# A change to a kernel

A Trainium2 kernel in raw Bass for eight cores. Each change is traced through the code before it is run; then its result is given, and at the end why.

## The inputs

From the reference program:

~~~python
D_MODEL = 1024
BATCH = 4
SEQ = 8192
DEPTH = 1
HEAD_DIM = 64
ATTN_HEADS = 8
KV_HEADS = 2
Q_PER_KV = ATTN_HEADS // KV_HEADS
WINDOW = 128
BLOCK = 128
ATTN_WIDTH = ATTN_HEADS * HEAD_DIM
KV_WIDTH = KV_HEADS * HEAD_DIM
POOL_WINDOWS = (2, 4, 8, 16)
POOL_GROUPS = len(POOL_WINDOWS)
POOL_WIDTH = D_MODEL - ATTN_WIDTH
POOL_GROUP_DIM = POOL_WIDTH // POOL_GROUPS
MIX_WIDTH = ATTN_WIDTH + POOL_WIDTH
IN_WIDTH = ATTN_WIDTH + 2 * KV_WIDTH + POOL_WIDTH
D_FF = ((8 * D_MODEL // 3 + 127) // 128) * 128
N_MOD = 9
ALPHA = (2.0 * DEPTH) ** 0.25
BETA = (8.0 * DEPTH) ** -0.25
LN_EPS = 1e-5
NEG_INF = -1e30
kernel_name = "hybrid_swa_sink_pool_macaron_deepnorm_adaln"
def setup_inputs(seed: int = 0) -> dict:
    key = jax.random.key(seed)
    ks = jax.random.split(key, 24)
    L, D, F = DEPTH, D_MODEL, D_FF
    nrm = lambda k, shape, s: jax.random.normal(k, shape, jnp.float32) * s
    col_scale = jnp.concatenate([
        jnp.ones((ATTN_WIDTH + KV_WIDTH,), jnp.float32),
        jnp.full((KV_WIDTH + POOL_WIDTH,), BETA, jnp.float32)])
    return {
        "x": nrm(ks[0], (BATCH, SEQ, D), 1.0),
        "c": nrm(ks[1], (BATCH, D), 1.0),
        "w_ada": nrm(ks[2], (L, D, N_MOD * D), 0.5 * D ** -0.5),
        "b_ada": nrm(ks[3], (L, N_MOD * D), 0.02),
        "ffn1_w_gate": nrm(ks[4], (L, D, F), D ** -0.5),
        "ffn1_w_up": nrm(ks[5], (L, D, F), BETA * D ** -0.5),
        "ffn1_w_down": nrm(ks[6], (L, F, D), BETA * F ** -0.5),
        "ln1_g": 1.0 + nrm(ks[7], (L, D), 0.02),
        "ln1_b": nrm(ks[8], (L, D), 0.02),
        "w_in": nrm(ks[9], (L, D, IN_WIDTH), D ** -0.5) * col_scale,
        "attn_sinks": nrm(ks[10], (L, ATTN_HEADS), 0.5),
        "pool_w_mix": nrm(ks[11], (L, POOL_GROUPS, POOL_GROUP_DIM, POOL_GROUP_DIM), POOL_GROUP_DIM ** -0.5),
        "pool_scale": 1.0 + nrm(ks[12], (L, POOL_WIDTH), 0.1),
        "w_out": nrm(ks[13], (L, MIX_WIDTH, D), BETA * MIX_WIDTH ** -0.5),
        "ln2_g": 1.0 + nrm(ks[14], (L, D), 0.02),
        "ln2_b": nrm(ks[15], (L, D), 0.02),
        "ffn2_w_gate": nrm(ks[16], (L, D, F), D ** -0.5),
        "ffn2_w_up": nrm(ks[17], (L, D, F), BETA * D ** -0.5),
        "ffn2_w_down": nrm(ks[18], (L, F, D), BETA * F ** -0.5),
        "ln3_g": 1.0 + nrm(ks[19], (L, D), 0.02),
        "ln3_b": nrm(ks[20], (L, D), 0.02),
    }
~~~

## The kernel

This version passes the check below. Parts that the changes do not touch are left out, as marked.

~~~python
import numpy as np
import ml_dtypes
from collections import deque
from contextlib import ExitStack
import concourse.bass as bass
import concourse.mybir as mybir
from concourse.bass_utils import run_bass_kernel_spmd
F32 = mybir.dt.float32
BF16 = mybir.dt.bfloat16
ALU = mybir.AluOpType
AF = mybir.ActivationFunctionType
D = 1024
FF = 2816
NFC = 22
SEQ = 8192
NOWN = 32
NBLK = 33
TOK_OWN = 4096
ALPHA = 2.0 ** 0.25
LN_EPS = 1e-5
EPS_POST = LN_EPS / (ALPHA * ALPHA)
POOL_WINDOWS = (2, 4, 8, 16)
ENG = ("pe", "act", "dve", "pool", "sp")
PG = 2048
NPAGE = 33
GSC = (0.5 / ALPHA, 1.0 / ALPHA, 0.5 / ALPHA)
class Buf:
    def __init__(self, name):
        self.name = name
        self.last_w = None
        self.readers = {}
        self.overlaps = []
def tie(a, b):
    a.overlaps.append(b)
    b.overlaps.append(a)
class Prog:
    def __init__(self, nc, es):
        self.nc = nc
        self.es = es
        self.sems = {e: es.enter_context(nc.semaphore("s_" + e)) for e in ENG}
        self.cnt = {e: 0 for e in ENG}
        self.dcnt = {}
        self.q = {e: [] for e in ENG}
        self.waited = {e: {} for e in ENG}
    def sem(self, name):
        self.sems[name] = self.es.enter_context(self.nc.semaphore(name))
        self.dcnt[name] = 0
        return name
    def op(self, eng, fn, reads=(), writes=(), dma=None, waits=()):
        need = {}
        def add(ev):
            if ev is not None and need.get(ev[0], 0) < ev[1]:
                need[ev[0]] = ev[1]
        for b in reads:
            add(b.last_w)
        for b in writes:
            for o in [b] + b.overlaps:
                add(o.last_w)
                for ev in o.readers.items():
                    add(ev)
        for ev in waits:
            add(ev)
        wl = []
        for k, v in need.items():
            if k == eng == "pe":
                continue
            if self.waited[eng].get(k, 0) >= v:
                continue
            self.waited[eng][k] = v
            wl.append((k, v))
        if dma is not None:
            self.dcnt[dma] += 16
            ev = (dma, self.dcnt[dma])
        else:
            self.cnt[eng] += 1
            ev = (eng, self.cnt[eng])
        self.q[eng].append((wl, fn, ev))
        for b in reads:
            if b.readers.get(ev[0], 0) < ev[1]:
                b.readers[ev[0]] = ev[1]
        for b in writes:
            b.last_w = ev
            b.readers = {}
        return ev
    def flush(self, block):
        qs, sems = self.q, self.sems
        def mk(eng):
            def body(e):
                for wl, fn, ev in qs[eng]:
                    for k, v in wl:
                        e.wait_ge(sems[k], v)
                    fn(e).then_inc(sems[ev[0]], 1 if ev[0] in ENG else 16)
            return body
# ... lines 94 to 98 left out
class Ring:
    def __init__(self, P, name, tiles):
        self.t = tiles
        self.B = [Buf(f"{name}{i}") for i in range(len(tiles))]
        self.ld = [P.sem(f"l_{name}{i}") for i in range(len(tiles))]
        self.st = [P.sem(f"t_{name}{i}") for i in range(len(tiles))]
        self.free = deque(range(len(tiles)))
class Banks:
    def __init__(self):
        self.busy = [False] * 8
        self.stamp = [0] * 8
        self.clock = 0
        self.B = [Buf(f"ps{i}") for i in range(8)]
# ... lines 112 to 125 left out
    def free(self, b, n):
        self.clock += 1
        for i in range(b, b + n):
            self.busy[i] = False
            self.stamp[i] = self.clock
def build_program():
    nc = bass.Bass("TRN2", target_bir_lowering=False)
    def din(name, shape, dt=F32):
        return nc.dram_tensor(name, list(shape), dt, kind="ExternalInput").ap()
    x_c = din("x_c", [NBLK, 128, D])
# ... lines 136 to 149 left out
    out_c = nc.dram_tensor("out_c", [NOWN, 128, D], F32, kind="ExternalOutput").ap()
    scr_x1 = nc.dram_tensor("scr_x1", [NBLK, 128, D], F32).ap()
    scr_x2 = nc.dram_tensor("scr_x2", [NOWN, 128, D], F32).ap()
    scr_n = [nc.dram_tensor(f"scr_n{i}", [NBLK, 128, D], BF16).ap() for i in range(3)]
    scr_g = [nc.dram_tensor(f"scr_g{i}", [1, D], F32).ap() for i in range(3)]
    with ExitStack() as es:
        P = Prog(nc, es)
        def sb(name, shape, dt=F32):
            return es.enter_context(nc.sbuf_tensor("t_" + name, list(shape), dt))
        W = sb("W", [128, NPAGE * PG], BF16)
# ... lines 160 to 162 left out
        xs_t = [sb(f"xs{i}", [128, D]) for i in range(5)]
# ... lines 164 to 175 left out
        ss = sb("ss", [128, 4, 4])
        stt = sb("stt", [128, 8, 2, 6])
        mhalf = sb("mhalf", [128, 1])
# ... lines 179 to 181 left out
        ps = es.enter_context(nc.psum_tensor("ps", [128, 8, 512], F32))
        aT = aTt[:].rearrange("p (f n) -> p f n", n=512)
        n_t = [nn[:, i * D:(i + 1) * D] for i in range(3)]
# ... lines 185 to 188 left out
        xs = Ring(P, "xs", xs_t)
        nr = Ring(P, "n", n_t)
        s_na = [P.sem(f"d_na{i}") for i in range(3)]
        s_nn = P.sem("d_nn")
# ... lines 193 to 199 left out
        B_ss = [Buf(f"ss{i}") for i in range(4)]
# ... lines 201 to 205 left out
        def bp(b, n=1):
            return bk.B[b:b + n]
        def pair(b):
            return ps[:, b:b + 2, :].rearrange("p a n -> p (a n)")
        B_x1 = [Buf(f"x1_{i}") for i in range(NBLK)]
        B_n = [[Buf(f"n{a}_{i}") for i in range(NBLK)] for a in range(3)]
        B_x2 = [Buf(f"x2_{i}") for i in range(NOWN)]
        B_none, B_ones = Buf("none"), Buf("ones")
        LNP = [(lng0, B_lng, s_lng, lnb0, B_lnb, s_lnb), (crow, B_crow, s_crow, gate, B_gate, s_gate),
               (lng0, B_lng, s_lng, lnb0, B_lnb, s_lnb)]
        AO = 5120
# ... lines 217 to 228 left out
        def region(name, lo, hi):
            b = Buf(name)
            for f in range(NFC):
                if f * 512 < hi and lo < (f + 1) * 512:
                    tie(b, B_aT[f])
            return b
        def inpage(name, *pages):
            b = Buf(name)
            for p in pages:
                tie(b, B_page[p])
            return b
# ... lines 240 to 261 left out
        H = [hT[:], aTt[:, 0:4096].rearrange("p (k n) -> p k n", n=512), n_t[2].rearrange("p (k n) -> p k n", n=128)]
        B_H = [[Buf(f"hT{i}") for i in range(8)], [region(f"hB{i}", i * 512, (i + 1) * 512) for i in range(8)], [nr.B[2]] * 8]
        s_H = [[P.sem(f"d_h{i}{q}") for q in range(2)] for i in range(3)]
        lanes = {"post": deque(), "pre": deque(), "w": deque()}
        def tick(n=1):
            for _ in range(n):
                for q in lanes.values():
                    while q:
                        try:
                            next(q[0])
                            break
                        except StopIteration:
                            q.popleft()
        def finish_lane(*names):
            while any(lanes[k] for k in names):
                tick()
        def take(ring):
            while not ring.free:
                tick()
            return ring.free.popleft()
        def gtake(ring):
            while not ring.free:
                yield
            return ring.free.popleft()
        ctr = {"sg": 0, "pre": 0, "post": 0}
        def nxt(k, n):
            v = ctr[k] % n
            ctr[k] += 1
            return v
        def stat_slot(lane):
            return nxt(lane, 4) + (4 if lane == "pre" else 0)
        def load(dst, src, buf, sem, eng="sp", reads=(), waits=()):
            return P.op(eng, lambda e: e.dma_start(out=dst, in_=src), reads=reads, writes=[buf], dma=sem, waits=waits)
        def load_ln(i, both=(0, 1)):
            g, Bg, sg_, b, Bb, sb_ = LNP[i]
            if 0 in both:
                load(g[:], lng_d[i].partition_broadcast(128), Bg, sg_)
            if 1 in both:
                load(b[:], lnb_d[i].partition_broadcast(128), Bb, sb_)
        def gu_page(f, fc):
            return fc if f == 0 else (11 + fc if fc < 8 else 14 + fc if fc < 19 else fc)
        def dn_page(f, fc):
            return 22 + fc // 2 if f == 0 else fc // 2
        def dn_off(f, fc):
            return (22 * PG if f == 0 else 0) + fc * D
        def cast_gu(f, fc, waits=()):
            p = gu_page(f, fc)
            P.op("pool", lambda e: e.dma_start(out=W[:, p * PG:(p + 1) * PG], in_=wgu_d[f][fc]), writes=[B_page[p]],
                 dma=s_page[p], waits=waits)
        def cast_dn(f, i):
            p = dn_page(f, 2 * i)
            P.op("pool", lambda e: e.dma_start(out=W[:, p * PG:(p + 1) * PG].rearrange("p (c n) -> p c n", n=D),
                                               in_=wdn_d[f][2 * i:2 * i + 2].rearrange("c p n -> p c n")),
                 writes=[B_page[p]], dma=s_page[p])
        def xs_load(src, B_src, waits=()):
            k = yield from gtake(xs)
            load(xs_t[k][:], src, xs.B[k], xs.ld[k], reads=[B_src], waits=waits)
            return k
        def dot(v, Bs, j):
            r, kk = divmod(j, 8)
            P.op("dve", lambda e: e.scalar_tensor_tensor(out=v, in0=v, scalar=1.0, in1=crow[:], op0=ALU.mult,
                                                         op1=ALU.mult, accum_out=msc[:, r, kk:kk + 1]),
                 reads=Bs + [B_crow], writes=Bs + [B_msc[r]])
            if kk == 7:
                mod_bias(r)
        def gate_out(i):
            r = 3 * i + 2
            P.op("dve", lambda e: e.tensor_scalar_mul(out=gsq[:, 0:8], in0=msc[:, r, :], scalar1=GSC[i]),
                 reads=[B_msc[r]], writes=[B_gsq])
            P.op("dve", lambda e: e.transpose(out=gsT[:], in_=gsq[:]), reads=[B_gsq], writes=[B_gsT])
            to = scr_g[i].rearrange("o (k q j) -> (o k) q j", q=4, j=32)
            for q in range(4):
                ev = P.op("sp", lambda e, q=q: e.dma_start(out=to[:, q, :], in_=gsT[32 * q:32 * q + 8, :]), reads=[B_gsT], dma=s_scg)
            B_scg[i].last_w = ev
        def mod_bias(r):
            if r % 3 == 2:
                P.op("dve", lambda e: e.tensor_tensor(out=msc[:, r, :], in0=msc[:, r, :], in1=bcol[:, r, :], op=ALU.add),
                     reads=[B_const, B_msc[r]], writes=[B_msc[r]])
                gate_out(r // 3)
            else:
                P.op("dve", lambda e: e.scalar_tensor_tensor(out=msc[:, r, :], in0=msc[:, r, :], scalar=float(r % 3),
                                                             in1=bcol[:, r, :], op0=ALU.add, op1=ALU.add),
                     reads=[B_const, B_msc[r]], writes=[B_msc[r]])
        def staged(items, use, ahead=2, rest=0, waits=()):
            pend = deque()
            for i, (src, B_src) in enumerate(items):
                k = yield from xs_load(src, B_src, waits if i == 0 else ())
                pend.append((k, i))
                yield
                if len(pend) > ahead:
                    k, j = pend.popleft()
                    use(k, j)
                    yield
                for _ in range(rest):
                    yield
            while pend:
                k, j = pend.popleft()
                use(k, j)
                yield
        def mods(lo, hi, ahead, rest=0):
            def use(k, i):
                dot(xs_t[k][:], [xs.B[k]], lo + i)
                xs.free.append(k)
            yield from staged([(adaT[j], B_none) for j in range(lo, hi)], use, ahead, rest)
        def load_gate(i, dst, buf, sem):
            load(dst, scr_g[i].partition_broadcast(128), buf, sem, reads=[B_scg[i]])
        def fold_out():
            kg = yield from gtake(xs)
            load_gate(1, xs_t[kg][:], xs.B[kg], xs.ld[kg])
            kw = yield from gtake(xs)
            load(xs_t[kw][:, 0:512], wmixT_d, xs.B[kw], xs.ld[kw])
            yield
            yield
            for g in range(4):
                P.op("dve", lambda e, g=g: e.tensor_scalar_mul(out=xs_t[kw][:, g * 128:(g + 1) * 128],
                                                               in0=xs_t[kw][:, g * 128:(g + 1) * 128], scalar1=small[:, 4 + g:5 + g]),
                     reads=[xs.B[kw], B_const], writes=[xs.B[kw]])
            yield
            def use(k, c):
                if c >= 4:
                    P.op("dve", lambda e: e.tensor_tensor(out=wo_v[:, c - 4, :], in0=xs_t[k][:], in1=xs_t[kg][:], op=ALU.mult),
                         reads=[xs.B[k], xs.B[kg]], writes=[B_page[5 + (c - 4) // 2]])
                else:
                    b = bk.get(2)
                    def mm(e):
                        for h in range(2):
                            ins = e.matmul(ps[:, b + h, :], lhsT=xs_t[kw][:, c * 128:(c + 1) * 128],
                                           rhs=xs_t[k][:, h * 512:(h + 1) * 512], start=True, stop=True)
                        return ins
                    P.op("pe", mm, reads=[xs.B[k], xs.B[kw]], writes=bp(b, 2))
                    P.op("dve", lambda e: e.tensor_tensor(out=wo_v[:, 4 + c, :], in0=pair(b), in1=xs_t[kg][:], op=ALU.mult),
                         reads=bp(b, 2) + [xs.B[kg]], writes=[B_page[7 + c // 2]])
                    bk.free(b, 2)
                    if c == 3:
                        xs.free.append(kw)
                if c == 7:
                    xs.free.append(kg)
                xs.free.append(k)
            yield from staged([(w_out_d[(c + 4) % 8], B_none) for c in range(8)], use, 1)
        def stats(src, B_src, s):
            for h in range(2):
                P.op("dve", lambda e, h=h: e.bn_stats(out=stt[:, s, h, :], in_=src[:, h * 512:(h + 1) * 512]), reads=[B_src], writes=[B_st[s]])
        def finish_stats(s, eps):
            P.op("dve", lambda e: e.bn_aggr(out=mv[:, s, :], in_=stt[:, s, :, :].rearrange("p a s -> p (a s)")), reads=[B_st[s]], writes=[B_st[s]])
            P.op("dve", lambda e: e.tensor_scalar_add(out=rs[:, s, 0:1], in0=mv[:, s, 1:2], scalar1=eps), reads=[B_st[s]], writes=[B_st[s]])
            P.op("pool", lambda e: e.tensor_tensor(out=rs[:, s, 1:2], in0=rs[:, s, 0:1], in1=mhalf[:], op=ALU.pow),
                 reads=[B_st[s], B_ones], writes=[B_rs[s]])
        def normalize(dst, B_dst, src, B_src, s):
            P.op("dve", lambda e: e.tensor_scalar(out=dst, in0=src, scalar1=mv[:, s, 0:1], scalar2=rs[:, s, 1:2], op0=ALU.subtract, op1=ALU.mult),
                 reads=[B_src, B_st[s], B_rs[s]], writes=[B_dst])
        def store(dst, B_dst, ring, k, eng="pool"):
            P.op(eng, lambda e: e.dma_start(out=dst, in_=ring.t[k] if ring is nr else ring.t[k][:]), reads=[ring.B[k]], writes=[B_dst],
                 dma=(ring.st if eng == "pool" else s_na)[k])
        def load_hT(a, blks, hb, rows=None):
            nb = len(blks)
            src = scr_n[a][blks[0]:blks[0] + nb].rearrange("b p d -> (b p) d")
            for q in range(2):
                P.op("sp", lambda e, q=q: e.dma_start_transpose(out=H[hb][:, 4 * q:4 * q + 4, 0:nb * 128], in_=src[:, q * 512:(q + 1) * 512]),
                     reads=[B_n[a][b] for b in blks], writes=B_H[hb][4 * q:4 * q + 4], dma=s_H[hb][q])
        def modulate(mi, hb, nb, engs):
            for kc in range(8):
                sc, sh = msc[:, 3 * mi + 1, kc:kc + 1], msc[:, 3 * mi, kc:kc + 1]
                v = H[hb][:, kc, 0:nb * 128]
                rd = [B_H[hb][kc], B_msc[3 * mi], B_msc[3 * mi + 1]]
                if engs[kc] == "d":
                    P.op("dve", lambda e, v=v, sc=sc, sh=sh: e.tensor_scalar(out=v, in0=v, scalar1=sc, scalar2=sh, op0=ALU.mult, op1=ALU.add),
                         reads=rd, writes=[B_H[hb][kc]])
                else:
                    P.op("act", lambda e, v=v, sc=sc, sh=sh: e.activation(out=v, in_=v, func=AF.Identity, scale=sc, bias=sh),
                         reads=rd, writes=[B_H[hb][kc]])
        def pre_gen(f, blks, done, waits=()):
            a = 2 * f
            pend, stq = deque(), deque()
            def use(k, i):
                s = stat_slot("pre")
                stats(xs_t[k], xs.B[k], s)
                finish_stats(s, LN_EPS)
                pend.append((k, s, blks[i]))
            def norm():
                k, s, blk = pend.popleft()
                kn = yield from gtake(nr)
                normalize(n_t[kn], nr.B[kn], xs_t[k][:], xs.B[k], s)
                xs.free.append(k)
                yield
                yield
                store(scr_n[a][blk], B_n[a][blk], nr, kn, "act")
                nr.free.append(kn)
                done.append(blk)
            src = [(x_c[b], B_none) if f == 0 else (scr_x2[b], B_x2[b]) for b in blks]
            for _ in staged(src, use, 1, waits=waits):
                yield
                if pend:
                    yield from norm()
            while pend:
                yield from norm()
        outs = []
        def post_gen(f, k, blk):
            r, B = xs_t[k], xs.B[k]
            lg, Bg, _, lb, Bb, _ = LNP[2 * f]
            s = stat_slot("post")
            stats(r, B, s)
            yield
            finish_stats(s, EPS_POST)
            P.op("dve", lambda e: e.scalar_tensor_tensor(out=r[:], in0=r[:], scalar=mv[:, s, 0:1], in1=lg[:], op0=ALU.subtract, op1=ALU.mult),
                 reads=[B, B_st[s], Bg], writes=[B])
            yield
            P.op("dve", lambda e: e.scalar_tensor_tensor(out=r[:], in0=r[:], scalar=rs[:, s, 1:2], in1=lb[:], op0=ALU.mult, op1=ALU.add),
                 reads=[B, B_rs[s], Bb], writes=[B])
            if f == 1:
                store(out_c[blk], B_none, xs, k)
                outs.append((xs.st[k], P.dcnt[xs.st[k]]))
                xs.free.append(k)
                return
            store(scr_x1[blk], B_x1[blk], xs, k)
            yield
            s2 = stat_slot("post")
            stats(r, B, s2)
            yield
            finish_stats(s2, LN_EPS)
            kn = yield from gtake(nr)
            yield
            normalize(n_t[kn], nr.B[kn], r[:], B, s2)
            store(scr_n[1][blk], B_n[1][blk], nr, kn)
            xs.free.append(k)
            nr.free.append(kn)
        def gateup(f, fc, T, split=False):
            b = bk.get(2)
            pg = gu_page(f, fc)
            def mm(e, kcs=range(8)):
                for kc in kcs:
                    for gu in range(2):
                        o = pg * PG + gu * 1024 + kc * 128
                        ins = e.matmul(ps[:, b + gu, 0:T], lhsT=W[:, o:o + 128], rhs=hT[:, kc, 0:T], start=(kc == 0), stop=(kc == 7))
                return ins
            def mg(e):
                for gu in range(2):
                    for kc in range(8):
                        o = pg * PG + gu * 1024 + kc * 128
                        ins = e.matmul(ps[:, b + gu, 0:T], lhsT=W[:, o:o + 128], rhs=hT[:, kc, 0:T], start=(kc == 0), stop=(kc == 7))
                return ins
            if split:
                for kc in range(8):
                    P.op("pe", lambda e, kc=kc: mm(e, [kc]), reads=[B_page[pg], B_H[0][kc]], writes=bp(b, 2))
            else:
                P.op("pe", mg, reads=[B_page[pg]] + B_H[0], writes=bp(b, 2))
            i = nxt("sg", 2)
            P.op("act", lambda e: e.activation(out=sgt[:, i, 0:T], in_=ps[:, b, 0:T], func=AF.Silu), reads=bp(b), writes=[B_sg[i]])
            P.op("dve", lambda e: e.tensor_tensor(out=aT[:, fc, 0:T], in0=ps[:, b + 1, 0:T], in1=sgt[:, i, 0:T], op=ALU.mult),
                 reads=bp(b + 1) + [B_sg[i]], writes=[B_aT[fc]])
            bk.free(b, 2)
        def down_mm(f, b, h, bank, lo, hi):
            def mm(e):
                for fc in range(lo, hi):
                    o = dn_off(f, fc) + h * 512
                    ins = e.matmul(ps[:, bank, :], lhsT=aT[:, fc, b * 128:(b + 1) * 128], rhs=W[:, o:o + 512],
                                   start=(fc == 0), stop=(fc == NFC - 1))
                return ins
            P.op("pe", mm, reads=B_aT[lo:hi] + [B_page[p] for p in sorted({dn_page(f, fc) for fc in range(lo, hi)})], writes=bp(bank))
        def fetch(f, b):
            src, B_src = (x_c, [B_none] * NBLK) if f == 0 else (scr_x2, B_x2)
            k = take(xs)
            load(xs_t[k][:], src[b], xs.B[k], xs.ld[k], reads=[B_src[b]])
            return k
        def gated(bank, h):
            P.op("dve", lambda e: e.tensor_tensor(out=ps[:, bank, :], in0=ps[:, bank, :], in1=gate[:, h * 512:(h + 1) * 512], op=ALU.mult),
                 reads=bp(bank) + [B_gate], writes=bp(bank))
        def residual(f, k, bank, blk):
            P.op("dve", lambda e: e.tensor_tensor(out=xs_t[k][:], in0=pair(bank), in1=xs_t[k][:], op=ALU.add),
                 reads=bp(bank, 2) + [xs.B[k]], writes=[xs.B[k]])
            bk.free(bank, 2)
            lanes["post"].append(post_gen(f, k, blk))
        def ffn(f, tiles, g_hook, d_hook, fc0=0):
            for t, blks in enumerate(tiles):
                nb = len(blks)
                last = t + 1 == len(tiles)
                first = f == 0 and t == 0
                ready = []
                for fc in range(fc0 if t == 0 else 0, NFC):
                    gateup(f, fc, nb * 128, first and fc == 0)
                    if fc == (10 if first else max(5, fc0)) and not last:
                        lanes["pre"].append(pre_gen(f, tiles[t + 1], ready, [(s_page[13], 16)] if first else ()))
                    g_hook(t, fc)
                    tick(2)
                if first:
                    finish_lane("pre")
                    load_hT(0, tiles[1], 0)
                    modulate(0, 0, 4, "aaaaaaaa")
                    bs = [bk.get(2) for _ in range(4)]
                    for i in range(NFC // 2):
                        for b in range(4):
                            for h in range(2):
                                down_mm(0, b, h, bs[b] + h, 2 * i, 2 * i + 2)
                    ys = []
                    for b in range(4):
                        k = take(xs)
                        P.op("act", lambda e, k=k, b=b: e.activation(out=xs_t[k][:], in_=pair(bs[b]), func=AF.Copy), reads=bp(bs[b], 2),
                             writes=[xs.B[k]])
                        bk.free(bs[b], 2)
                        ys.append(k)
                    lanes["w"].append(first_gate(ys, blks))
                    continue
                if not last:
                    while len(ready) < len(tiles[t + 1]):
                        tick()
                xk = [fetch(f, blks[0])]
                for b in range(nb):
                    bank = bk.get(2)
                    if b == 0:
                        down_mm(f, b, 0, bank, 0, 20)
                        down_mm(f, b, 0, bank, 20, NFC)
                    else:
                        down_mm(f, b, 0, bank, 0, NFC)
                    if b + 1 < nb:
                        xk.append(fetch(f, blks[b + 1]))
                    if b == 0 and not last:
                        load_hT(2 * f, tiles[t + 1], 0)
                        modulate(2 * f, 0, len(tiles[t + 1]), "aaaaaaaa")
                    gated(bank, 0)
                    tick()
                    if last:
                        d_hook(b, 0)
                    down_mm(f, b, 1, bank + 1, 0, NFC)
                    gated(bank + 1, 1)
                    if last and f == 0 and b == nb - 1:
                        load_ln(1, (1,))
                    residual(f, xk[b], bank, blks[b])
                    if last:
                        d_hook(b, 1)
                    tick(2)
        def proj_qk(hb, blks, c):
            T = len(blks) * 128
            b = bk.get(1)
            def mm(e):
                for kc in range(8):
                    ins = e.matmul(ps[:, b, 0:T], lhsT=win_v[:, kc, c * 128:(c + 1) * 128], rhs=H[hb][:, kc, 0:T], start=(kc == 0), stop=(kc == 7))
                return ins
            P.op("pe", mm, reads=B_page[0:5] + B_H[hb], writes=bp(b))
            if c < 4:
                qb = ((blks[0] - 1) // 4) % 2
                P.op("act", lambda e: e.activation(out=qT[qb][:, c, 0:T], in_=ps[:, b, 0:T], func=AF.Copy), reads=bp(b), writes=[B_qT[qb]])
            else:
                s = (blks[0] - 1) % 8
                P.op("act", lambda e: e.activation(out=kT[:, s:s + len(blks), :].rearrange("p s n -> p (s n)"), in_=ps[:, b, 0:T], func=AF.Copy),
                     reads=bp(b), writes=B_kT[s:s + len(blks)])
            bk.free(b, 1)
        def proj_v(hb, j, b):
            p0 = bk.get(2)
            def mm(e):
                for kc in range(8):
                    l = H[hb][:, kc, j * 128:(j + 1) * 128]
                    for h in range(2):
                        ins = e.matmul(ps[:, p0 + h, 0:320], lhsT=l, rhs=win_v[:, kc, 640 + h * 320:960 + h * 320], start=(kc == 0), stop=(kc == 7))
                return ins
            P.op("pe", mm, reads=B_page[0:5] + B_H[hb], writes=bp(p0, 2))
            sc = small[:, 8:9] if b == 0 else 1.0
            P.op("act", lambda e: e.activation(out=vp[:, b % 6, :].rearrange("p (a n) -> p a n", n=320), in_=ps[:, p0:p0 + 2, 0:320],
                                               func=AF.Copy if b else AF.Identity, scale=sc),
                 reads=bp(p0, 2) + [B_const], writes=[B_vp[b % 6]])
            bk.free(p0, 2)
        def e_slot(n):
            return n % 2 + (2 if n < 2 else 0)
        def scores(n):
            gb, iE = n + 1, e_slot(n)
            qb = (n // 4) % 2
            for jj in range(2):
                sl = (gb - 2 + jj) % 8
                b = bk.get(2)
                def mm(e, sl=sl, b=b):
                    for kv in range(2):
                        ins = e.matmul(ps[:, b + kv, :].rearrange("p (c q) -> p c q", c=4), lhsT=kT[kv * 64:(kv + 1) * 64, sl, :],
                                       rhs=qT[qb][kv * 64:(kv + 1) * 64, :, (n % 4) * 128:(n % 4 + 1) * 128], start=True, stop=True)
                    return ins
                P.op("pe", mm, reads=[B_kT[sl], B_qT[qb]], writes=bp(b, 2))
                P.op("act", lambda e, jj=jj, b=b: e.activation(out=E_v[iE][:, jj, :, :], in_=ps[:, b:b + 2, :], func=AF.Exp, scale=0.125),
                     reads=bp(b, 2), writes=[B_Ej[iE][jj]])
                bk.free(b, 2)
                mi = 0 if jj else (2 if n == 0 else 1)
                ev = E_v[iE][:, jj, :, :].rearrange("p k (c q) -> p (k c) q", q=128)
                P.op("dve", lambda e, ev=ev, mi=mi: e.tensor_tensor(out=ev, in0=ev, in1=masks[:, mi, :].unsqueeze(1).to_broadcast([128, 8, 128]),
                                                                    op=ALU.mult), reads=[B_Ej[iE][jj], B_am], writes=[B_Ej[iE][jj]])
        def attend(n, between=None):
            gb, iE, iA = n + 1, e_slot(n), n % 2
            sp_, sc_ = (gb - 1) % 6, gb % 6
            b = bk.get(2)
            def mm(e):
                for jj in range(2):
                    for kv in range(2):
                        ins = e.matmul(ps[kv * 64:(kv + 1) * 64, b + 1, :], lhsT=ones[:], rhs=E_v[iE][:, jj, kv, :],
                                       start=(jj == 0), stop=(jj == 1))
                return ins
            def mo(e):
                for jj, sl in ((0, sp_), (1, sc_)):
                    for kv in range(2):
                        ins = e.matmul(ps[kv * 64:(kv + 1) * 64, b, :], lhsT=vp[:, sl, kv * 64:(kv + 1) * 64], rhs=E_v[iE][:, jj, kv, :],
                                       start=(jj == 0), stop=(jj == 1))
                return ins
            P.op("pe", mm, reads=B_Ej[iE] + [B_ones], writes=bp(b + 1))
            P.op("pe", mo, reads=[B_vp[sp_], B_vp[sc_]] + B_Ej[iE], writes=bp(b))
            b2 = bk.get(1)
            a0 = 8 if n == 0 else 4
            def mmp(e):
                for g in range(4):
                    e.matmul(ps[:, b2, g * 128:(g + 1) * 128], lhsT=vp[:, sp_, 128 + g * 128:256 + g * 128], rhs=amat[:, g, :], start=True, stop=False)
                    ins = e.matmul(ps[:, b2, g * 128:(g + 1) * 128], lhsT=vp[:, sc_, 128 + g * 128:256 + g * 128], rhs=amat[:, a0 + g, :],
                                   start=False, stop=True)
                return ins
            P.op("pe", mmp, reads=[B_vp[sp_], B_vp[sc_], B_am], writes=bp(b2))
            P.op("dve", lambda e: e.tensor_tensor(out=den.rearrange("p (c q) -> p c q", c=4), in0=ps[:, b + 1, :].rearrange("p (c q) -> p c q", c=4),
                                                  in1=small[:, 0:4].unsqueeze(2).to_broadcast([128, 4, 128]), op=ALU.add),
                 reads=bp(b + 1) + [B_const], writes=[B_den])
            P.op("act", lambda e: e.activation(out=pool_v[iA].rearrange("p c q -> p (c q)"), in_=ps[:, b2, :], func=AF.Copy),
                 reads=bp(b2), writes=[B_pool[iA]])
            bk.free(b2, 1)
            P.op("act", lambda e: e.activation(out=den, in_=den, func=AF.Ln), reads=[B_den], writes=[B_den])
            P.op("act", lambda e: e.activation(out=den, in_=den, func=AF.Exp, scale=-1.0), reads=[B_den], writes=[B_den])
            if between:
                between()
            P.op("dve", lambda e: e.tensor_tensor(out=attn_v[iA].rearrange("p c q -> p (c q)"), in0=ps[:, b, :], in1=den, op=ALU.mult),
                 reads=bp(b) + [B_den], writes=[B_attn[iA]])
            bk.free(b, 2)
        def mix_stats(k):
            s = stat_slot("post")
            stats(xs_t[k], xs.B[k], s)
            finish_stats(s, EPS_POST)
            return s
        def mix_norm(k, s, n):
            r, B = xs_t[k], xs.B[k]
            lg, Bg, _, lb, Bb, _ = LNP[1]
            P.op("dve", lambda e: e.scalar_tensor_tensor(out=r[:], in0=r[:], scalar=mv[:, s, 0:1], in1=lg[:], op0=ALU.subtract, op1=ALU.mult),
                 reads=[B, B_st[s], Bg], writes=[B])
            P.op("act", lambda e: e.activation(out=r[:], in_=r[:], func=AF.Copy, scale=rs[:, s, 1:2]), reads=[B, B_rs[s]], writes=[B])
            P.op("pool", lambda e: e.tensor_tensor(out=r[:], in0=r[:], in1=lb[:], op=ALU.add), reads=[B, Bb], writes=[B])
            store(scr_x2[n], B_x2[n], xs, k)
            xs.free.append(k)
        def mix_out(n, k):
            iA = n % 2
            b = bk.get(2)
            def mm(e):
                for h in range(2):
                    for c in range(8):
                        l = attn_v[iA][:, c, :] if c < 4 else pool_v[iA][:, c - 4, :]
                        ins = e.matmul(ps[:, b + h, :], lhsT=l, rhs=wo_v[:, c, h * 512:(h + 1) * 512], start=(c == 0), stop=(c == 7))
                return ins
            P.op("pe", mm, reads=[B_attn[iA], B_pool[iA]] + B_page[5:9], writes=bp(b, 2))
            P.op("dve", lambda e: e.tensor_tensor(out=xs_t[k][:], in0=pair(b), in1=xs_t[k][:], op=ALU.add),
                 reads=bp(b, 2) + [xs.B[k]], writes=[xs.B[k]])
            bk.free(b, 2)
# ... lines 709 to 711 left out
        for i in range(4):
            load(x0_v[i], x_c[i], B_x0[i], s_x0[i])
        for dst, src in ((bcol[:].rearrange("p r k -> p (r k)"), bcol_d), (ident[:], ident_d), (small[:], small_d)):
            ev = P.op("act", lambda e, dst=dst, src=src: e.dma_start(out=dst, in_=src), dma=s_const)
        B_const.last_w = ev
        P.op("act", lambda e: e.activation(out=crow[:], in_=crow[:], func=AF.Silu), reads=[B_crow], writes=[B_crow])
        P.op("dve", lambda e: e.memset(ones[:], 1.0), writes=[B_ones])
        P.op("dve", lambda e: e.memset(mhalf[:], -0.5), writes=[B_ones])
        P.op("dve", lambda e: e.memset(gsq[:], 0.0), writes=[B_gsq])
        stage = [W[:, (17 + j) * PG:(18 + j) * PG].bitcast(F32) for j in range(16)]
        s_ada = [P.sem(f"d_ada{j}") for j in range(16)]
        ada_ev = []
        for j in range(16):
            ada_ev.append(load(stage[j], adaT[j], B_page[17 + j], s_ada[j]))
        kns0 = [(n_t[take(nr)], nr.B[i]) for i in range(3)] + [(n0_v, B_n0)]
        for i, (dst, B_dst) in enumerate(kns0):
            P.op("act", lambda e, i=i, dst=dst: e.activation(out=dst, in_=x0_v[i], func=AF.Identity, accum_out=ss[:, i, 0:1]),
                 reads=[B_x0[i]], writes=[B_dst, B_ss[i]])
            P.op("act", lambda e, i=i: e.activation(out=ss[:, i, 0:1], in_=ss[:, i, 0:1], func=AF.Copy, scale=-1.0 / D),
                 reads=[B_ss[i]], writes=[B_ss[i]])
            P.op("act", lambda e, i=i, dst=dst: e.activation(out=dst, in_=x0_v[i], func=AF.Square, bias=ss[:, i, 0:1], accum_out=ss[:, i, 1:2]),
                 reads=[B_x0[i], B_ss[i]], writes=[B_dst, B_ss[i]])
            P.op("pool", lambda e, i=i: e.tensor_scalar(out=ss[:, i, 1:2], in0=ss[:, i, 1:2], scalar1=1.0 / D, scalar2=LN_EPS, op0=ALU.mult,
                                                        op1=ALU.add), reads=[B_ss[i]], writes=[B_ss[i]])
            P.op("pool", lambda e, i=i: e.tensor_tensor(out=ss[:, i, 2:3], in0=ss[:, i, 1:2], in1=mhalf[:], op=ALU.pow),
                 reads=[B_ss[i], B_ones], writes=[B_ss[i]])
        for i, (dst, B_dst) in enumerate(kns0):
            P.op("act", lambda e, i=i: e.activation(out=ss[:, i, 3:4], in_=ss[:, i, 0:1], func=AF.Copy, scale=ss[:, i, 2:3]),
                 reads=[B_ss[i]], writes=[B_ss[i]])
            P.op("act", lambda e, i=i, dst=dst: e.activation(out=dst, in_=x0_v[i], func=AF.Identity, scale=ss[:, i, 2:3], bias=ss[:, i, 3:4]),
                 reads=[B_x0[i], B_ss[i]], writes=[B_dst])
        P.op("act", lambda e: e.activation(out=small[:, 0:4], in_=small[:, 0:4], func=AF.Exp), reads=[B_const], writes=[B_const])
        for j in range(16):
            dot(stage[j], [B_page[17 + j]], j)
        for fc in range(NFC):
            cast_gu(0, fc, waits=[ada_ev[12]] if fc == 0 else ())
        for i in range(NFC // 2):
            cast_dn(0, i)
        for q in range(2):
            b0 = bk.get(2)
            tv = ps[:, b0:b0 + 2, :].bitcast(BF16).rearrange("p a (b n) -> p (a b) n", n=512)
            def tr(e, q=q, tv=tv):
                for j in range(4):
                    kc = 4 * q + j
                    for b in range(4):
                        ins = e.transpose(out=tv[:, j, b * 128:(b + 1) * 128], in_=kns0[b][0][:, kc * 128:(kc + 1) * 128], identity=ident[:])
                return ins
            P.op("pe", tr, reads=[B for _, B in kns0] + [B_const], writes=bp(b0, 2))
            for j in range(4):
                kc = 4 * q + j
                sc, sh = msc[:, 1, kc:kc + 1], msc[:, 0, kc:kc + 1]
                rd = bp(b0, 2) + [B_msc[0], B_msc[1]]
                if j // 2:
                    P.op("dve", lambda e, j=j, kc=kc, sc=sc, sh=sh, tv=tv: e.tensor_scalar(out=hT[:, kc, :], in0=tv[:, j, :], scalar1=sc, scalar2=sh,
                                                                                         op0=ALU.mult, op1=ALU.add), reads=rd, writes=[B_H[0][kc]])
                else:
                    P.op("act", lambda e, j=j, kc=kc, sc=sc, sh=sh, tv=tv: e.activation(out=hT[:, kc, :], in_=tv[:, j, :], func=AF.Identity,
                                                                                      scale=sc, bias=sh), reads=rd, writes=[B_H[0][kc]])
            bk.free(b0, 2)
        nr.free.extend((0, 1, 2))
        def first_gate(ys, blks):
            spots = [(lng0[:], [B_lng], s_lng), (lnb0[:], [B_lnb], s_lnb), (gate[:], [B_gate], s_gate),
                     (nn[:, 0:2 * D].bitcast(F32), [nr.B[0], nr.B[1]], s_nn)]
            nr.free.remove(0)
            nr.free.remove(1)
            def ld(j):
                v, Bs, sm = spots[j % 4]
                P.op("sp", lambda e: e.dma_start(out=v, in_=adaT[16 + j]), writes=Bs, dma=sm, waits=[(s_page[30], 16)])
            for j in range(4):
                ld(j)
            for j in range(8):
                dot(spots[j % 4][0], spots[j % 4][1], 16 + j)
                if j < 4:
                    ld(j + 4)
                yield
            nr.free.extend((0, 1))
            load_gate(0, gate[:], B_gate, s_gate)
            load_ln(0)
            yield
            for b in range(4):
                k = yield from xs_load(x_c[blks[b]], B_none)
                yield
                y = ys[b]
                P.op("dve", lambda e, y=y: e.tensor_tensor(out=xs_t[y][:], in0=xs_t[y][:], in1=gate[:], op=ALU.mult),
                     reads=[xs.B[y], B_gate], writes=[xs.B[y]])
                yield
                P.op("dve", lambda e, y=y, k=k: e.tensor_tensor(out=xs_t[y][:], in0=xs_t[y][:], in1=xs_t[k][:], op=ALU.add),
                     reads=[xs.B[y], xs.B[k]], writes=[xs.B[y]])
                xs.free.append(k)
                lanes["post"].append(post_gen(0, y, blks[b]))
                yield
        own0 = [1, 2, 3, 4]
        def g_hook0(t, fc):
            if t == 1 and fc == 12:
                lanes["w"].append(mods(24, 72, 1, 3))
            if t == len(tiles0) - 1:
                if fc == 0:
                    finish_lane("w")
                    load_ln(1, (0,))
                if fc == 6:
                    P.op("pool", lambda e: e.dma_start(out=W[:, 0:5 * PG], in_=w_in_d), writes=B_page[0:5], dma=s_page[0])
                if fc == 9:
                    lanes["w"].append(fold_out())
                if fc == 14:
                    while 2 not in nr.free:
                        tick()
                    nr.free.remove(2)
                    load_hT(1, [0], 2)
                    modulate(1, 2, 1, "dddddddd")
                if fc == NFC - 1:
                    load(amat.rearrange("p s n -> p (s n)"), amat_d, B_am, s_am)
                    load(masks.rearrange("p s n -> p (s n)"), masks_d, B_am, s_am)
                    load_hT(1, own0, 0)
                    modulate(1, 0, 4, "aaaaaaaa")
        def d_hook0(b, h):
            if (b, h) == (0, 0):
                proj_qk(2, [0], 4)
                proj_v(2, 0, 0)
                nr.free.append(2)
                proj_qk(0, own0, 4)
            elif (b, h) == (0, 1):
                proj_qk(0, own0, 0)
                proj_qk(0, own0, 1)
            elif (b, h) == (1, 0):
                proj_qk(0, own0, 2)
                proj_qk(0, own0, 3)
            elif (b, h) == (1, 1):
                proj_v(0, 0, 1)
                proj_v(0, 1, 2)
                scores(0)
            elif (b, h) == (2, 0):
                scores(1)
        ffn(0, tiles0, g_hook0, d_hook0)
        xk = {}
        def fetch_x1(n):
            k = take(xs)
            load(xs_t[k][:], scr_x1[n + 1], xs.B[k], xs.ld[k], reads=[B_x1[n + 1]])
            xk[n] = k
        nxt_tile = [[4 * t + 1 + j for j in range(4)] for t in range(9)]
# ... lines 851 to 855 left out
        for i in (0, 1):
            while i not in nr.free:
                tick()
            nr.free.remove(i)
        fetch_x1(0)
        G = 0
        def more_g():
            nonlocal G
            gateup(1, G, 512)
            G += 1
        def proj(hb, nb, what):
            for kind, j in what:
                if kind == "v":
                    proj_v(hb, j, nb[j])
                else:
                    proj_qk(hb, nb, j)
        plan = [([("k", 4)], [("q", 0), ("q", 1)]), ([("q", 2), ("q", 3)], []), ([("v", 0)], [("v", 1)]), ([("v", 2)], [("v", 3)])]
        prev = None
        for n in range(NOWN):
# ... lines 875 to 878 left out
            if n < 17:
                cast_gu(1, n)
            elif n in (27, 28):
                cast_gu(1, n - 10)
            if n >= 28:
                cast_dn(1, n - 28)
            if n + 1 < NOWN:
                fetch_x1(n + 1)
            if prev is not None:
                s = mix_stats(prev[0])
            if n + 2 < NOWN:
# ... lines 890 to 892 left out
            if t == 7:
                more_g()
            post = (lambda p=prev, s=s: mix_norm(p[0], s, p[1])) if prev is not None else None
            if n + 1 < NOWN:
                attend(n + 1, post)
            elif post:
                post()
            if n:
# ... lines 901 to 905 left out
            if n == 0:
                proj(hb, nb, pa + pb)
            if t < 6 and i == 0:
                load_hT(1, nxt_tile[t + 2], t % 2)
            if t < 6 and i == 2:
                modulate(1, t % 2, 4, "adadadad")
            if 8 <= n < 24:
                j, ph = divmod(n - 8, 4)
                if ph == 0:
                    load(x2_v[j % 2], scr_x2[j], B_xv[j % 2], s_xv[j % 2], reads=[B_x2[j]])
                elif ph == 1:
                    sj = stat_slot("pre")
                    stats(x2_v[j % 2], B_xv[j % 2], sj)
                    finish_stats(sj, LN_EPS)
                elif ph == 3:
                    normalize(n_t[2], nr.B[2], x2_v[j % 2], B_xv[j % 2], sj)
                    store(scr_n[2][j], B_n[2][j], nr, 2)
            if n == 24:
                load_hT(2, [0, 1, 2, 3], 0)
            if n == 26:
                modulate(2, 0, 4, "adadadad")
            if n < 7:
                tick(3)
            elif n == 7:
                finish_lane("post")
                load_ln(2)
                nr.free.remove(2)
        nr.free.extend((0, 1, 2))
        s = mix_stats(prev[0])
        mix_norm(prev[0], s, prev[1])
        for fc in (19, 20, 21):
# ... lines 937 to 941 left out
        finish_lane("post")
        P.op("pool", lambda e: e.nop(), waits=outs)
        with nc.Block() as blk:
            P.flush(blk)
    return nc
_NC_CACHE = {}
def _consts():
# ... lines 949 to 952 left out
    gen = np.zeros((2, 4, 128, 128), np.float32)
    first = np.zeros((4, 128, 128), np.float32)
    for g, w in enumerate(POOL_WINDOWS):
        for t in range(128):
# ... lines 957 to 962 left out
            n = min(t + 1, w)
            for u in range(max(t - w + 1, 0), t + 1):
                first[g, u, t] += 1.0 / n
            first[g, t, t] -= 1.0
    return cur, prev, gen, first
def kernel(x, c, w_ada, b_ada, ffn1_w_gate, ffn1_w_up, ffn1_w_down, ln1_g, ln1_b,
           w_in, attn_sinks, pool_w_mix, pool_scale, w_out, ln2_g, ln2_b,
           ffn2_w_gate, ffn2_w_up, ffn2_w_down, ln3_g, ln3_b):
    f32 = lambda a: np.ascontiguousarray(np.asarray(a, dtype=np.float32))
    x, c = f32(x), f32(c)
    if "nc" not in _NC_CACHE:
        _NC_CACHE["nc"] = build_program()
    nc = _NC_CACHE["nc"]
    bf = ml_dtypes.bfloat16
    cur, prev, gen, first = _consts()
    def gu(wg, wu):
        a = np.stack([f32(wg[0]), f32(wu[0])]).reshape(2, 8, 128, NFC, 128)
        return np.ascontiguousarray(a.transpose(3, 2, 0, 1, 4)).reshape(NFC, 128, PG)
# ... lines 981 to 1004 left out
    for core in range(8):
# ... lines 1006 to 1011 left out
        sm = small.copy()
# ... lines 1013 to 1020 left out
    for core in range(8):
# ... lines 1022 to 1025 left out
~~~

## The check

Each version is built for the chip and then run in the instruction-level simulator with its race detector on. The run must end, and the outputs must be finite and agree with the reference within bounds. A version can fail by a data race, a semaphore race, a deadlock, NaN or inf, wrong values, a read of memory that it has not written, or a refusal by the build. The simulator fills memory that was never written with NaN and refuses most reads of bytes that still belong to an earlier tile.

## Change 1, to the kernel above

~~~diff
--- before.py
+++ after.py
@@ -454,6 +454,41 @@
                     yield from norm()
             while pend:
                 yield from norm()
+        def pre_act(blks, done):
+            pend = deque()
+            def use(k, i):
+                pend.append((k, i))
+            def norm():
+                k, i = pend.popleft()
+                kn = yield from gtake(nr)
+                x, Bx, d, Bd = xs_t[k][:], xs.B[k], n_t[kn], nr.B[kn]
+                P.op("act", lambda e: e.activation(out=d, in_=x, func=AF.Identity, accum_out=ss[:, i, 0:1]), reads=[Bx], writes=[Bd, B_ss[i]])
+                P.op("act", lambda e: e.activation(out=ss[:, i, 0:1], in_=ss[:, i, 0:1], func=AF.Copy, scale=-1.0 / D),
+                     reads=[B_ss[i]], writes=[B_ss[i]])
+                yield
+                P.op("act", lambda e: e.activation(out=d, in_=x, func=AF.Square, bias=ss[:, i, 0:1], accum_out=ss[:, i, 1:2]),
+                     reads=[Bx, B_ss[i]], writes=[Bd, B_ss[i]])
+                P.op("pool", lambda e: e.tensor_scalar(out=ss[:, i, 1:2], in0=ss[:, i, 1:2], scalar1=1.0 / D, scalar2=LN_EPS, op0=ALU.mult,
+                                                       op1=ALU.add), reads=[B_ss[i]], writes=[B_ss[i]])
+                P.op("pool", lambda e: e.tensor_tensor(out=ss[:, i, 2:3], in0=ss[:, i, 1:2], in1=mhalf[:], op=ALU.pow),
+                     reads=[B_ss[i], B_ones], writes=[B_ss[i]])
+                yield
+                yield
+                P.op("act", lambda e: e.activation(out=ss[:, i, 3:4], in_=ss[:, i, 0:1], func=AF.Copy, scale=ss[:, i, 2:3]),
+                     reads=[B_ss[i]], writes=[B_ss[i]])
+                P.op("act", lambda e: e.activation(out=d, in_=x, func=AF.Identity, scale=ss[:, i, 2:3], bias=ss[:, i, 3:4]),
+                     reads=[Bx, B_ss[i]], writes=[Bd])
+                xs.free.append(k)
+                yield
+                store(scr_n[0][blks[i]], B_n[0][blks[i]], nr, kn, "act")
+                nr.free.append(kn)
+                done.append(blks[i])
+            for _ in staged([(x_c[b], B_none) for b in blks], use, 1):
+                yield
+                if pend:
+                    yield from norm()
+            while pend:
+                yield from norm()
         outs = []
         def post_gen(f, k, blk):
             r, B = xs_t[k], xs.B[k]
@@ -538,7 +573,10 @@
                 ready = []
                 for fc in range(fc0 if t == 0 else 0, NFC):
                     gateup(f, fc, nb * 128, first and fc == 0)
-                    if fc == (10 if first else max(5, fc0)) and not last:
+                    if f == 0 and t == 1:
+                        if fc == 8:
+                            lanes["pre"].append(pre_act(tiles[t + 1], ready))
+                    elif fc == (10 if first else max(5, fc0)) and not last:
                         lanes["pre"].append(pre_gen(f, tiles[t + 1], ready, [(s_page[13], 16)] if first else ()))
                     g_hook(t, fc)
                     tick(2)
@@ -784,25 +822,34 @@
                 if j < 4:
                     ld(j + 4)
                 yield
-            nr.free.extend((0, 1))
             load_gate(0, gate[:], B_gate, s_gate)
             load_ln(0)
-            yield
+            v, Bs, sm = spots[3]
+            P.op("sp", lambda e: e.dma_start(out=v, in_=x_c[blks[0]]), writes=Bs, dma=sm)
+            nk = yield from xs_load(x_c[blks[1]], B_none)
+            for _ in range(5):
+                yield
             for b in range(4):
-                k = yield from xs_load(x_c[blks[b]], B_none)
-                yield
                 y = ys[b]
                 P.op("dve", lambda e, y=y: e.tensor_tensor(out=xs_t[y][:], in0=xs_t[y][:], in1=gate[:], op=ALU.mult),
                      reads=[xs.B[y], B_gate], writes=[xs.B[y]])
                 yield
-                P.op("dve", lambda e, y=y, k=k: e.tensor_tensor(out=xs_t[y][:], in0=xs_t[y][:], in1=xs_t[k][:], op=ALU.add),
-                     reads=[xs.B[y], xs.B[k]], writes=[xs.B[y]])
-                xs.free.append(k)
+                if b:
+                    v, Bs = xs_t[nk][:], [xs.B[nk]]
+                P.op("dve", lambda e, y=y, v=v: e.tensor_tensor(out=xs_t[y][:], in0=xs_t[y][:], in1=v, op=ALU.add),
+                     reads=[xs.B[y]] + Bs, writes=[xs.B[y]])
+                if b:
+                    xs.free.append(nk)
+                    if b < 3:
+                        nk = yield from xs_load(x_c[blks[b + 1]], B_none)
+                else:
+                    nr.free.extend((0, 1))
                 lanes["post"].append(post_gen(0, y, blks[b]))
-                yield
+                for _ in range(5 if b else 2):
+                    yield
         own0 = [1, 2, 3, 4]
         def g_hook0(t, fc):
-            if t == 1 and fc == 12:
+            if t == 2 and fc == 2:
                 lanes["w"].append(mods(24, 72, 1, 3))
             if t == len(tiles0) - 1:
                 if fc == 0:
~~~

### Trace

1. The diff, hunk by hunk.
- Hunk 1 adds `pre_act`: statistics on ACT and Pool through `ss[:, i, 0:4]` and `B_ss[i]`, an `nr` slot, an `xs` slot, and a store to `scr_n[0]` from the ACT queue.
- Hunk 2 makes `ffn` append `pre_act(tiles[t + 1], ready)` at `f == 0`, `t == 1`, `fc == 8` in place of `pre_gen`.
- Hunk 3 rewrites the tail of `first_gate`. `nr` slots 0 and 1 are kept longer, x block `blks[0]` is loaded into `spots[3]` (`nn[:, 0:2 * D]` as fp32) on `s_nn`, and the other x blocks go through `nk`.
- Hunk 4, in `g_hook0`, moves `mods(24, 72, 1, 3)` from t=1, fc=12 to t=2, fc=2.

2. `pre_act`, indices and operands. `ss` is [128, 4, 4] and `B_ss` has four entries, so a tile of up to four blocks gives i from 0 to 3. The definition of `tiles0` is not printed, but `hT` is used 512 wide, which is four blocks. The ACT, Pool, Pool, ACT chain is the same as in the printed prologue. Pool touches only SBUF `ss` and `mhalf`. The first ACT step after Pool reads `ss[:, i, 2:3]` with `B_ss[i]` in `reads`, so it waits for Pool's event. Every byte read has been written: columns 0, 1 and 2 first, then 3.

3. Do the deferred lambdas in `pre_act` capture names that are changed later? `Prog.op` stores `fn` in `self.q`, and `body` calls `fn(e)` only at flush, after the whole trace is built. Names must therefore keep their value until then. In `norm()` the names `k, i, kn, x, d` are assigned once per call, and each call has its own frame. Nothing there is rebound.

4. The same question for `first_gate`. The new lines are `v, Bs, sm = spots[3]` and `P.op("sp", lambda e: e.dma_start(out=v, in_=x_c[blks[0]]), writes=Bs, dma=sm)`. This lambda has no default for `v`; it reads the generator's variable when it is called. In the loop, `if b: v, Bs = xs_t[nk][:], [xs.B[nk]]` rebinds that variable for b = 1, 2, 3. `ld(j)` escapes this because its `v` is local to each call. The add escapes it through `v=v`. The new load does not: at flush its destination is `xs_t[nk][:]` with nk from b = 3. The bookkeeping (`writes=Bs`) was evaluated at once, so its waits and its event belong to `nr.B[0]` and `nr.B[1]`.

5. Which slot is nk at b = 3? Call the four slots in `ys` y0 to y3, and F the fifth, the only one free when `first_gate` starts. Tile 1 runs `tick(2)` per fc.
- Ticks 1 to 8: the eight dots.
- Tick 9: gate load, LN loads, the new load, then `xs_load(x_c[blks[1]])`, which takes F.
- Tick 14: multiply of y0. Tick 15: its add; post_gen(y0) is queued.
- Tick 17: multiply of y1. `pre_act` has its first turn and finds no free slot.
- Tick 18: add of y1, F is appended to the free queue and taken at once for `blks[2]`. y0 is still in post, so the queue held only F.
- Tick 21: post releases y0. The pre lane, ahead of w in the lane order, takes it the same tick.
- Tick 23: multiply of y2. Tick 24: its add, F released. y1 began post at tick 21 and is not released before tick 26, so F is taken again for `blks[3]`.

At b = 3, nk is F. The stray DMA thus writes `xs_t[F]`.

6. Is the stray write ordered with the accesses of F? On SP the next instruction that touches F is `load(xs_t[F], x_c[blks[1]])`. `Prog.op` gives that load waits for `xs.B[F]` only: the earlier last writer and readers, and none of them is `s_nn`. Both are [128, 1024] fp32 writes to the same bytes, issued back to back from one queue. Per the Trainium skill's page on DMA, two DMAs through the same engine and queue are not ordered in their writes; only a completion semaphore orders them. The first wait on this `s_nn` value is the DVE add of y0, long after the second load was issued. Nothing orders the two writes: a write-write race on F.

7. What does the b = 0 add read? It has `v=v` bound to the nn view and waits for `s_nn`, whose increment really follows the write into F. The nn bytes hold what dot 7 left, `adaT[23]` times `crow`. So y0 would get that product as its residual input instead of x: finite but wrong. These bytes were written, so this is no uninitialised read.

8. Slots, a possible deadlock. `pre_act` holds at most two `xs` slots because `norm()` releases the first before `staged` asks for another. While waiting at b = 2 `first_gate` would hold y2 and y3 only. Main holds one slot while it asks for a second. Two plus two plus a post slot that frees itself fits five, and post or pre can still take `nr` slot 2 before slots 0 and 1 return at b = 0. No cycle is found.

9. The move of `mods`. It runs behind `first_gate` in lane "w", and `finish_lane("w")` at the last tile's fc = 0 still drains it before `fold_out` and `modulate(1, ...)`. The values of msc rows 3 and up are therefore produced before their first use. The move closes.

10. Weighing. The late-bound `v` redirects the x load of `blks[0]` into `xs_t[F]`, while its waits and its event describe nn. Its write has no order against the next SP load of F, on every schedule, and the race detector is on. The wrong residual of y0 is equally certain, but it shows only in the final comparison. The forecast is a data race on the `xs` slot, with wrong values behind it.

Verdict before the run: it fails with a data race (chance of passing: 3 in 100).

### Result

The version failed with a data race.

~~~text
RaceCondition: Single-core race (core 0)
WRITE(t_xs3) without proper synchronization with prior op WRITE(t_xs3) that updates d_nn to 48, but this WRITE only waited on d_nn >= 32. Both are SDMA packets (numbered per (queue, engine) ring, over the whole run, in the order their producers registered them): prior is packets on HWDGE queue of SP (qSPDynamicHW) engines 0,1,2,3,4,5,6,7,8,9,10,11,12,13,14,15 (#42 on engine 0); current is packets on HWDGE queue of SP (qSPDynamicHW) engines 0,1,2,3,4,5,6,7,8,9,10,11,12,13,14,15 (#43 on engine 0): same ring (engine 0), but no packet from #42 up to (not including) #43 carries DMB or WB, and a bit [cut]
Prior Instruction I-20037 :  SP DMACopy out=[dt.float32@t_xs3_set:[[1024, 128], [1, 1024]]] in=[dt.float32@x_c_set:[[1024, 128], [1, 1024]]] queue=qSPDynamicHW mode=Copy oob_is_err=True cce_op=AluOpType.bypass single_packet=False ant_dge_precooked=True  update:S[d_nn]+=16
Current Instruction I-20039 :  SP DMACopy out=[dt.float32@t_xs3_set:[[1024, 128], [1, 1024]]] in=[dt.float32@x_c_set+131072:[[1024, 128], [1, 1024]]] queue=qSPDynamicHW mode=Copy oob_is_err=True cce_op=AluOpType.bypass single_packet=False ant_dge_precooked=True  update:S[l_xs3]+=16
~~~

## Trying a fix

Steps 4 to 6 of the trace found this fault. I-20037 is the load of `blks[0]`, with `d_nn` reaching 48, yet its output is `t_xs3`; I-20039 is the load of `blks[1]` on `l_xs3`. The rebound `v` is the slip; the message is cut after "and a bit".

~~~diff
--- before.py
+++ after.py
@@ -826,5 +826,5 @@
             load_ln(0)
             v, Bs, sm = spots[3]
-            P.op("sp", lambda e: e.dma_start(out=v, in_=x_c[blks[0]]), writes=Bs, dma=sm)
+            P.op("sp", lambda e, v=v: e.dma_start(out=v, in_=x_c[blks[0]]), writes=Bs, dma=sm)
             nk = yield from xs_load(x_c[blks[1]], B_none)
             for _ in range(5):
~~~

With `v=v` the load keeps the nn view that `spots[3]` gives, the same bytes its waits and its `d_nn` event describe, so `t_xs3` has one writer and the add of y0 reads x. The other lambdas of the change bind `v` or use names set once per call. No wait, slot or semaphore is added. What remains is a fault that the race hid, likely only in lines left out or in the slot order. Chance of passing: 88 in 100.

The patched version passed the check.

The pass confirms that the load of `blks[0]` and its records now agree on the `nn` view. The patch cures the fault, adds no order and gives up no part of the change; the patched version was not run on a chip. The forecast's "`t_xs3` has one writer" is false: `blks[1]`, `blks[2]` and `blks[3]` are all loaded there in turn.

## Why change 1 failed

Late binding decides the case: `op` stores `fn` and `flush` calls it after tracing, while the waits and the event are computed at once. The Trainium skill's DMA page adds that the writes of two DMAs on one engine and queue are not ordered. Before the change the x blocks were loaded through `xs_load` and `load`, where `dst` is local to each call, so address and records agreed. A chip would be harmed: the two writes are unordered, and by the code the b = 0 add reads `nn` bytes that never received `x_c[blks[0]]` (not run).

The trace in hindsight. The forecast was right. Step 4 decided it, and steps 5 and 6 supplied the slot and the missing wait.

Step 7's second fault, the wrong residual for y0, comes from the same lambda and is absent from the patched version; its wrong value was not run. The pass of the patched version settles in the simulator the doubts of steps 2, 8 and 9 about `ss`, slot deadlock and the moved `mods`. Step 2 took four blocks from the 512-wide use of `hT`, since `tiles0` is not printed. Step 1 miscounts the diff: it has three hunks, and what the step calls hunk 4 is the end of the third.

To carry over. Where a change adds a deferred lambda to a generator or function that later rebinds a name used in it, check whether that name is bound by a default argument or by a helper's own call, as in `load`; otherwise the emitted address and the recorded buffers can differ.
